# A change to a kernel

A Trainium2 kernel in Tile. Each change is traced through the code before it is run; then its result is given, and at the end why.

## The inputs

From the reference program:

~~~python
D_MODEL = 2048
BATCH = 1
SEQ = 512
DEPTH = 1
MIX_WIDTH = D_MODEL
MLA_WIDTH = D_MODEL // 2
HGRN_WIDTH = MIX_WIDTH - MLA_WIDTH
MLA_HEADS = 8
MLA_V_DIM = MLA_WIDTH // MLA_HEADS
MLA_NOPE_DIM = 128
MLA_ROPE_DIM = 64
MLA_Q_RANK = D_MODEL // 4
MLA_KV_RANK = D_MODEL // 8
ROPE_BASE = 10000.0
Q_BLOCK = 128
HGRN_HEADS = 8
HGRN_KEY_DIM = 128
HGRN_VAL_DIM = HGRN_WIDTH // HGRN_HEADS
HGRN_QK_WIDTH = HGRN_HEADS * HGRN_KEY_DIM
HGRN_CHUNK = 64
D_FF = 4 * D_MODEL
NORM_EPS = 1e-6
N_MOD = 6
IN_WIDTH = MLA_Q_RANK + MLA_KV_RANK + MLA_ROPE_DIM + 3 * HGRN_QK_WIDTH + 2 * HGRN_WIDTH
kernel_name = "hymba_mla_hgrn2_adaln_encoder_layer"
_drawn_inputs = setup_inputs
def setup_inputs(seed: int = 0) -> dict:
    key = jax.random.key(seed)
    ks = jax.random.split(key, 24)
    f32 = jnp.float32
    def nrm(k, shape, fan_in, s=1.0):
        return jax.random.normal(k, shape, f32) * (s * fan_in ** -0.5)
    def gain(k, shape):
        return 1.0 + 0.05 * jax.random.normal(k, shape, f32)
    offs = jax.random.randint(ks[2], (BATCH, 1), 0, 1024, dtype=jnp.int32)
    positions = (jnp.arange(SEQ, dtype=jnp.int32)[None, :] + offs).astype(jnp.int32)
    return {
        "x": jax.random.normal(ks[0], (BATCH, SEQ, D_MODEL), f32),
        "c": jax.random.normal(ks[1], (BATCH, D_MODEL), f32),
        "positions": positions,
        "w_mod": nrm(ks[3], (DEPTH, D_MODEL, N_MOD * D_MODEL), D_MODEL, 0.5),
        "b_mod": 0.01 * jax.random.normal(ks[4], (DEPTH, N_MOD * D_MODEL), f32),
        "pre_mix_g": gain(ks[5], (DEPTH, D_MODEL)),
        "post_mix_g": gain(ks[6], (DEPTH, D_MODEL)),
        "pre_mlp_g": gain(ks[7], (DEPTH, D_MODEL)),
        "post_mlp_g": gain(ks[8], (DEPTH, D_MODEL)),
        "w_in": nrm(ks[9], (DEPTH, D_MODEL, IN_WIDTH), D_MODEL),
        "q_norm_g": gain(ks[10], (DEPTH, MLA_Q_RANK)),
        "kv_norm_g": gain(ks[11], (DEPTH, MLA_KV_RANK)),
        "w_uq": nrm(ks[12], (DEPTH, MLA_Q_RANK, MLA_HEADS * (MLA_NOPE_DIM + MLA_ROPE_DIM)), MLA_Q_RANK),
        "w_ukv": nrm(ks[13], (DEPTH, MLA_KV_RANK, MLA_HEADS * (MLA_NOPE_DIM + MLA_V_DIM)), MLA_KV_RANK),
        "hgrn_norm_g": gain(ks[14], (DEPTH, HGRN_VAL_DIM)),
        "hgrn_lb_logits_fwd": 0.1 * jax.random.normal(ks[15], (DEPTH + 1, HGRN_QK_WIDTH), f32),
        "hgrn_lb_logits_bwd": 0.1 * jax.random.normal(ks[16], (DEPTH + 1, HGRN_QK_WIDTH), f32),
        "w_out": nrm(ks[17], (DEPTH, MIX_WIDTH, D_MODEL), MIX_WIDTH),
        "w_up": nrm(ks[18], (DEPTH, D_MODEL, D_FF), D_MODEL),
        "w_down": nrm(ks[19], (DEPTH, D_FF, D_MODEL), D_FF),
    }
def setup_inputs(seed=0):
    import zlib
    import numpy as np
    out = dict(_drawn_inputs(seed))
    spreads = {}
    factors = {'b_mod': 3.315,
     'post_mix_g': 3.703,
     'pre_mlp_g': 3.606,
     'post_mlp_g': 3.915,
     'q_norm_g': 8.0,
     'kv_norm_g': 8.0,
     'hgrn_norm_g': 17.537,
     'hgrn_lb_logits_fwd': 3.898,
     'hgrn_lb_logits_bwd': 4.306}
    for name, (base, spread) in spreads.items():
        noise = np.random.default_rng([zlib.crc32(name.encode()), seed]).standard_normal(out[name].shape)
        drawn = base * np.exp(spread * noise) if base else spread * noise
        out[name] = __import__('jax').numpy.asarray(drawn.astype(out[name].dtype))
    for name, factor in factors.items():
        out[name] = (out[name] * factor).astype(out[name].dtype)
    return out
~~~

## The kernel

This version passes the check below. Parts that the changes do not touch are left out, as marked.

~~~python
from contextlib import ExitStack
import numpy as np
import concourse.bass as bass
import concourse.tile as tile
from concourse import mybir
from concourse.masks import make_identity
from concourse._compat import with_exitstack
F32 = mybir.dt.float32
F32R = mybir.dt.float32r
I32 = mybir.dt.int32
U8 = mybir.dt.uint8
AF = mybir.ActivationFunctionType
ALU = mybir.AluOpType
AX = mybir.AxisListType
PSUM = bass.MemoryType.PSUM
DRAM = bass.MemoryType.DRAM
P = 128
S = 512
NT = S // P
D = 2048
KD = D // P
FF = 8192
HEADS = 8
EPS = 1e-6
O_Q, O_KV, O_HQ, O_FF, O_FB, O_HI, O_HG = 0, 512, 832, 1856, 2880, 3904, 4928
SM_SCALE = 192.0 ** -0.5
LEVELS = [1, 2, 4, 8, 16, 32, 64]
MAGIC = 12582912.0
PRI = 35
def _pieces(value, n):
    out, rest = [], np.float64(value)
    for _ in range(n):
        p = np.array([rest], np.float32)
        p.view(np.uint32)[:] &= np.uint32(0xFFFFF000)
        out.append(float(p[0]))
        rest = rest - np.float64(p[0])
    return out
@with_exitstack
def encoder_layer(ctx: ExitStack, tc: tile.TileContext, a, out):
    nc = tc.nc
    def pool(name, bufs=1, **kw):
        return tc.tile_pool(name=name, bufs=bufs, reuse_waits="tile", **kw)
    def ap(t, off, dims):
        return bass.AP(t.tensor, t.offset + off, [list(t.ap[0])] + [list(d) for d in dims])
    const = ctx.enter_context(pool("const"))
    stream = ctx.enter_context(pool("stream", 3))
    small = ctx.enter_context(pool("small", 2))
    banks = {}
    def psum(n_mm, n_sd):
        if banks:
            banks["ctx"].close()
        banks["ctx"] = ExitStack()
        banks["mm"] = banks["ctx"].enter_context(pool("mm", n_mm, space=PSUM))
        banks["sd"] = banks["ctx"].enter_context(pool("sd", n_sd, space=PSUM))
# ... lines 55 to 58 left out
    w_mod, w_in, w_uq, w_ukv = a["w_mod"][0], a["w_in"][0], a["w_uq"][0], a["w_ukv"][0]
    w_out, w_up, w_down = a["w_out"][0], a["w_up"][0], a["w_down"][0]
    x2_d = dram.tile([S, D], F32, name="x2_d")
    def mmt(name):
        return banks["mm"].tile([P, 512], F32, tag="mm", name=name)
    def sdt(name):
        return banks["sd"].tile([P, 512], F32, tag="sd", name=name)
    ident = const.tile([P, P], F32, name="ident")
    make_identity(nc, ident)
    ones = const.tile([P, P], F32, name="ones")
    nc.vector.memset(ones, 1.0)
    eps = const.tile([P, 1], F32, name="eps")
    nc.vector.memset(eps, EPS)
    cols = const.tile([P, 96], F32, name="cols")
    cols2 = const.tile([P, 38], F32, name="cols2")
    cond = const.tile([P, KD], F32, name="cond")
    lbA = const.tile([P, 16], F32, name="lbA")
    lbN = const.tile([P, 16], F32, name="lbN")
    lbB = const.tile([P, 16], F32, name="lbB")
    hgb = const.tile([P, P], F32, name="hgb")
    cosT = const.tile([P, NT, 64], F32, name="cosT")
    sinT = const.tile([P, NT, 64], F32, name="sinT")
    hs = const.tile([P, KD], F32, name="hs")
    hb = const.tile([P, KD], F32, name="hb")
    hs2 = const.tile([P, KD], F32, name="hs2")
    hb2 = const.tile([P, KD], F32, name="hb2")
    def rows(v, lo, hi):
        return v[0, lo * P:hi * P].rearrange("(r p) -> r p", p=P)
    with pool("setup") as sp:
        stc = sp.tile([P, KD], F32, name="stc")
        nc.scalar.dma_start(stc, a["c"][0].rearrange("(p k) -> p k", k=KD))
        th = sp.tile([P, KD], F32, name="cth")
# ... lines 91 to 96 left out
    def lower_bounds(sp):
        st2 = sp.tile([P, P], F32, name="st2")
# ... lines 99 to 105 left out
        lb = sp.tile([P, 16], F32, name="lb")
        mx = sp.tile([P, 16], F32, name="lmx")
        e0 = sp.tile([P, 16], F32, name="le0")
        e1 = sp.tile([P, 16], F32, name="le1")
# ... lines 110 to 124 left out
    def rope_tables(sp):
        posi = sp.tile([P, NT], I32, name="posi")
        nc.scalar.dma_start(posi, a["positions"][0].rearrange("(t p) -> p t", p=P), allow_slow_non_contiguous=True)
        ifq = sp.tile([P, 32], F32, name="ifq")
        nc.scalar.dma_start(ifq, a["inv_freq"][0:1, :].partition_broadcast(P)[:, 0, :])
        posf = sp.tile([P, NT], F32, name="posf")
        nc.vector.tensor_copy(posf, posi)
        ang = sp.tile([P, NT, 32], F32, name="ang")
        nh = sp.tile([P, NT, 32], F32, name="nh")
        nl = sp.tile([P, NT, 32], F32, name="nl")
# ... lines 135 to 147 left out
        s1 = sp.tile([P, NT, 32], F32, name="s1")
        nc.scalar.activation(s1, ang, AF.Sin)
        sh = sp.tile([P, NT, 32], F32, name="shalf")
# ... lines 151 to 156 left out
    def load(pieces, nk, w, own=None):
        raw = own() if own else stream.tile([P, 1024], F32, tag="raw", name="raw", bufs=4)
        v = raw[:, :nk * w].rearrange("p (k n) -> p k n", k=nk)
        off = 0
        for src, n in pieces:
            dst = v[:, :, off:off + n]
            if src.shape[1] != nk:
                dst = dst[:, 0].rearrange("p (g c) -> p g c", g=2)
            nc.sync.dma_start(dst, src)
            off += n
        return raw, v
    def split(raw, n):
        H = stream.tile([P, 1024], F32R, tag="wH", name="wH")
        nc.scalar.copy(H[:, :n], raw[:, :n])
        L = stream.tile([P, 1024], F32R, tag="wL", name="wL", bufs=2)
        nc.vector.tensor_tensor(L[:, :n], raw[:, :n], H[:, :n].bitcast(F32), ALU.subtract)
        return H, L
    def wslice(w, k0, nk, c0, n):
        return w[k0 * P:(k0 + nk) * P, c0:c0 + n].rearrange("(k p) n -> p k n", p=P)
    def chunk(pieces, nk, w):
        with tc.high_priority(offset=PRI):
            raw, _ = load(pieces, nk, w)
            H, L = split(raw, nk * w)
        return [t[:, :nk * w].rearrange("p (k n) -> p k n", k=nk) for t in (H, L)]
    def mm3(o, s_h, s_l, m_h, m_l, first, last):
        nc.tensor.matmul(o, s_h, m_h, start=first, stop=False)
        nc.tensor.matmul(o, s_h, m_l, start=False, stop=False)
        nc.tensor.matmul(o, s_l, m_h, start=False, stop=last)
    def hl(h_out, l_out, src):
        nc.scalar.copy(h_out, src)
        nc.vector.tensor_tensor(l_out, src, h_out.bitcast(F32), ALU.subtract)
    def rstd(r, ss, n):
        nc.scalar.activation(r, ss, AF.Sqrt, bias=eps[:, 0:1], scale=1.0 / n)
        nc.vector.reciprocal(r, r)
    def interleave(units, n):
        for _ in range(n):
            if units:
                units.pop(0)()
    def mod_block(accs, spans, fin, own=None, pri=PRI):
# ... lines 196 to 198 left out
        def source(k0, nk):
            rows_ = w_mod.rearrange("(p k) n -> p k n", k=KD)[:, k0:k0 + nk]
            if nk > 1 or len(spans) == 1:
                return [(rows_[:, :, col:col + n], n) for col, n in spans]
            (c0, n), (c1, _) = spans
            return [(rows_[:, 0, c0:c0 + 2 * (c1 - c0)].rearrange("p (g c) -> p g c", g=2)[:, :, 0:n], 2 * n)]
        def step(c):
            def run():
                with tc.high_priority(offset=pri):
                    _, v = load(source(nk * c, nk), nk, w, own)
                    for k in range(nk):
                        kt = nk * c + k
                        if kt == 0:
                            st["acc"] = accs.tile([P, 1024], F32, tag="modacc", name="modacc", bufs=2)
                            nc.vector.tensor_scalar(st["acc"][:, :w], v[:, k, :], cond[:, 0:1], None, ALU.mult)
                        else:
                            nc.vector.scalar_tensor_tensor(st["acc"][:, :w], v[:, k, :], cond[:, kt:kt + 1],
                                                           st["acc"][:, :w], ALU.mult, ALU.add)
            return run
        def end():
            with tc.high_priority(offset=pri):
                fin(st["acc"])
        return [step(c) for c in range(KD // nk)] + [end]
    def to_cols(h_b, h_s, b_b, b_s, g):
        def fin(acc):
            ps = sdt("modc")
            n = h_b.shape[-1]
            for j in range(2 * n):
                nc.tensor.matmul(ps[:, j:j + 1], acc[:, j * P:(j + 1) * P], ones[:, 0:1], start=True, stop=True)
            nc.vector.tensor_tensor(h_b, ps[:, 0:n], b_b, ALU.add)
            nc.vector.tensor_tensor(h_s, ps[:, n:2 * n], b_s, ALU.add)
            nc.vector.scalar_tensor_tensor(h_s, h_s, 1.0, g, ALU.add, ALU.mult)
        return fin
    def to_row(dst, col, gv, gcol):
        def fin(acc):
            for o in (0, 512):
                bb = gp.tile([P, 512], F32, tag="modb", name="modb", bufs=1)
                nc.sync.dma_start(bb, a["b_mod"][0:1, col + o:col + o + 512].partition_broadcast(P)[:, 0, :])
                gb = gp.tile([P, 512], F32, tag="modg", name="modg", bufs=1)
                nc.sync.dma_start(gb, gv[0:1, gcol + o:gcol + o + 512].partition_broadcast(P)[:, 0, :])
                ps = sdt("modr")
                nc.tensor.matmul(ps, ones, acc[:, o:o + 512], start=True, stop=True)
                d = dst[:, o:o + 512]
                nc.vector.tensor_tensor(d, ps, bb, ALU.add)
                nc.vector.tensor_tensor(d, d, gb, ALU.mult)
        return fin
    def blk(t, i):
        return t[:, 4 * i:4 * i + 4]
    with ExitStack() as ph:
        hp = ph.enter_context(pool("hp"))
        hH = hp.tile([P, KD, S], F32R, name="hH")
        hL = hp.tile([P, KD, S], F32R, name="hL")
        hg = ph.enter_context(pool("hg"))
        masks = hg.tile([P, len(LEVELS), P], U8, name="masks")
        gt_t = {}
        def q_tile():
            return hg.tile([P, S], F32, tag="q", name="q", bufs=2)
        def z_tile():
            return hg.tile([P, 2, S], F32, tag="z", name="z", bufs=2)
        def v_tile():
            return hg.tile([P, NT, 256], F32, tag="v", name="v", bufs=2)
        def pair_pieces(kind, p, k0, nk):
            o1, o2 = (O_HQ, O_FF) if kind == "qf" else (O_FB, O_HI)
            return [(wslice(w_in, k0, nk, o1 + 256 * p, 256), 256), (wslice(w_in, k0, nk, o2 + 256 * p, 256), 256)]
        def group_pieces(gid, k0, nk):
            kind, p = gid
            if kind == "hg":
                return [(wslice(w_in, k0, nk, O_HG + 512 * p, 512), 512)], 512
            if kind == "ql":
                return [(wslice(w_in, k0, nk, O_Q, 512), 512)], 512
            if kind == "kv":
                return [(wslice(w_in, k0, nk, O_KV, 320), 320)], 320
            return pair_pieces(kind, p, k0, nk), 512
        def bank_mms(gid, n, o, kt, H, L, k, first, last):
            kind = gid[0]
            if kind in ("hg", "ql", "kv"):
                w = 320 if kind == "kv" else 512
                ts_ = slice(n * P, (n + 1) * P)
                mm3(o[:, :w], hH[:, kt, ts_], hL[:, kt, ts_], H[:, k, :], L[:, k, :], first, last)
            elif kind == "qf" or n < 2:
                ns = slice(n * P, (n + 1) * P)
                mm3(o, H[:, k, ns], L[:, k, ns], hH[:, kt, :], hL[:, kt, :], first, last)
            else:
                for t in (2 * n - 4, 2 * n - 3):
                    ts_ = slice(t * P, (t + 1) * P)
                    ov = o[:, (t % 2) * 256:(t % 2) * 256 + 256]
                    mm3(ov, hH[:, kt, ts_], hL[:, kt, ts_], H[:, k, 256:512], L[:, k, 256:512],
                        first and t % 2 == 0, last and t % 2 == 1)
        def group_mms(gid, pss, kt, H, L, k, first, last):
            for n in range(4):
                bank_mms(gid, n, pss[n], kt, H, L, k, first, last)
        def run_block(gid, k0, k1, units, per, steps=(), rate=0.0):
            credit = 0.0
            pss = [mmt(f"g{gid[0]}{gid[1]}_{n}") for n in range(4)]
            for kt in range(k0, k1, 2):
                pcs, w = group_pieces(gid, kt, 2)
                H, L = chunk(pcs, 2, w)
                interleave(units, per)
                for n in range(4):
                    for k in range(2):
                        bank_mms(gid, n, pss[n], kt + k, H, L, k, kt + k == k0, kt + k == k1 - 1)
                    credit += rate / 4
                    if credit >= 1:
                        credit -= 1
                        advance(steps)
            return pss
        def start_block(gid, k0, k1, units, per, tiles):
            hl_ = []
            for kt in range(k0, k1, 2):
                pcs, w = group_pieces(gid, kt, 2)
                hl_.append(chunk(pcs, 2, w))
                interleave(units, per)
            for n, d in enumerate(acc_dst(gid, tiles)):
                ps = mmt(f"s{gid[0]}_{n}")
                for kt in range(k0, k1):
                    H, L = hl_[(kt - k0) // 2]
                    bank_mms(gid, n, ps, kt, H, L, kt % 2, kt == k0, kt == k1 - 1)
                with tc.high_priority(offset=PRI):
                    if k0 == 0:
                        nc.scalar.copy(d, ps)
                    else:
                        nc.vector.tensor_tensor(d, d, ps, ALU.add)
        def acc_dst(gid, tiles):
            kind = gid[0]
            if kind == "hg":
                return [tiles[gid][:, t, :] for t in range(NT)]
            if kind == "qf":
                q0, q1, z0, z1 = tiles[gid]
                return [q0, q1, z0[:, 0, :], z1[:, 0, :]]
            z0, z1, v = tiles[gid]
            return [z0[:, 1, :], z1[:, 1, :], v[:, 0:2, :].rearrange("p a b -> p (a b)"),
                    v[:, 2:4, :].rearrange("p a b -> p (a b)")]
        def evac_direct(gid, pss, tiles):
            d = acc_dst(gid, tiles)
            ctx_ = tc.high_priority(offset=PRI)
            ctx_.__enter__()
            for n in range(4):
                if gid[0] == "qf" and n >= 2 or gid[0] == "bi" and n < 2:
                    nc.scalar.activation(d[n], pss[n], AF.Tanh, scale=0.5)
                else:
                    nc.scalar.copy(d[n], pss[n])
            ctx_.__exit__(None, None, None)
        def hgrn_head(hd, q, z, v, j, gate, raw):
            w = wk
            if raw:
                nc.scalar.activation(z, z, AF.Tanh, scale=0.5)
            KR = w.tile([P, 2, S], F32, tag="KR", name="KR")
            QP = w.tile([P, 2, S], F32, tag="QP", name="QP")
# ... lines 347 to 350 left out
            M = w.tile([P, S], F32, tag="M", name="M", bufs=2)
            nc.vector.tensor_tensor(M, KR[:, 0, :], KR[:, 1, :], ALU.add)
            def merged(t, h):
                return ap(t, 0, [[2 * h, S // (2 * h)], [S + h, 2], [1, h]])
            def take(h):
                M = w.tile([P, S], F32, tag="M", name="M", bufs=2)
                nc.scalar.copy(M.rearrange("p (x b i) -> p x b i", b=2, i=h), merged(KR, h))
                return M
            yield
            A = w.tile([P, NT, S], F32, tag="A", name="A")
            Adiag = ap(A, 0, [[S + P, NT], [1, P]])
            ps = sdt("hd")
            for t in range(NT):
                ts_ = slice(t * P, (t + 1) * P)
                nc.tensor.matmul(ps[:, ts_], M[:, ts_], q[:, ts_], start=True, stop=True)
            nc.scalar.copy(Adiag, ps.rearrange("p (t s) -> p t s", t=NT))
            M = take(1)
# ... lines 368 to 371 left out
            for h in LEVELS + [128, 256]:
                if h < 128:
                    ps = sdt("hl")
                    for t in range(NT):
                        ts_ = slice(t * P, (t + 1) * P)
                        nc.tensor.matmul(ps[:, ts_], M[:, ts_],
                                         ap(QP, t * P, [[2 * h, P // (2 * h)], [S + h, 2], [1, h]]),
                                         start=True, stop=True)
                elif h == 128:
                    ps = sdt("h128")
                    for t in range(0, NT, 2):
                        for b in range(2):
                            src, dst = (t, t + 1) if b == 0 else (t + 1, t)
                            o = ps[:, (t + b) * P:(t + b + 1) * P]
                            nc.tensor.matmul(o, KR[:, b, src * P:(src + 1) * P], QP[:, 1 - b, dst * P:(dst + 1) * P],
                                             start=True, stop=True)
                else:
                    for b in range(2):
                        ps = sdt("h256")
# ... lines 391 to 396 left out
                if h < 256:
                    kv, qv = merged(KR, h), merged(QP, h)
                    if h == 1:
                        KRE.tensor_tensor(kv, kv, ap(z, 1, [[2, np_], [S - 1, 2], [0, 1]]), ALU.mult)
                    else:
                        KRE.tensor_tensor(kv, kv, ap(T, 1, [[2, np_], [nblk - 1, 2], [0, h]]), ALU.mult)
                    Mn = take(2 * h) if h < 64 else None
                    if h == 1:
                        for d in range(2):
                            qh = QP[:, 1 - d, 1 - d::2]
                            nc.vector.tensor_tensor(qh, qh, z[:, d, d::2], ALU.mult)
                    else:
                        nc.vector.tensor_tensor(qv, qv, ap(T, nblk + 1, [[2, np_], [nblk - 1, 2], [0, h]]), ALU.mult)
                if h < 128:
                    odd = LEVELS.index(h) % 2
                    T2 = w.tile([P, 3, np_], F32, tag=f"T{2 + odd}", name="T2")
                    if h == 64:
                        gv = gate[:, :, (hd % 4) * P:(hd % 4 + 1) * P]
                        sg = w.tile([P, S], F32, tag="M", name="sg", bufs=2).rearrange("p (t e) -> p t e", t=NT)
# ... lines 416 to 419 left out
                    if h == 1:
                        zv = z.rearrange("p d (x i) -> p d x i", i=2)
                        nc.gpsimd.tensor_tensor(T2[:, 0:2, :], zv[:, :, :, 0], zv[:, :, :, 1], ALU.mult)
                        nc.gpsimd.tensor_tensor(T2[:, 2, :], zv[:, 0, :, 0], zv[:, 0, :, 1], ALU.mult)
                    else:
                        nc.gpsimd.tensor_tensor(T2, ap(T, 0, [[nblk, 3], [2, np_]]), ap(T, 1, [[nblk, 3], [2, np_]]),
                                                ALU.mult)
                    T = T2
# ... lines 428 to 430 left out
                    M = Mn
# ... lines 432 to 440 left out
            r_t = w.tile([P, S], F32, tag="M", name="rt", bufs=2).rearrange("p (t e) -> p t e", t=NT)
            ss = small.tile([P, NT], F32, tag="ss", name="ss")
# ... lines 443 to 450 left out
            for t in range(NT):
                nc.tensor.transpose(ps[:, t * P:(t + 1) * P], r_t[:, t, :], ident)
            hl(recH[:, :, hd, :], recL[:, :, hd, :], ps.rearrange("p (t s) -> p t s", t=NT))
            yield
        def hgrn_pair(p, tiles, raw):
            q0, q1, z0, z1 = tiles[("qf", p)]
            v = tiles[("bi", p)][2]
            g = [hgrn_head(2 * p + j, q, z, v, j, gt_t[p // 2], raw) for j, (q, z) in enumerate(((q0, z0), (q1, z1)))]
            for _ in range(11):
                next(g[0])
                yield
            for a in g[0]:
                next(g[1])
                yield
            yield from g[1]
        def advance(steps):
            for _ in steps:
                return
        def pair_tiles(kind, p, tiles):
            if kind == "qf":
                tiles[("qf", p)] = [q_tile(), q_tile(), z_tile(), z_tile()]
            else:
                tiles[("bi", p)] = tiles[("qf", p)][2:] + [v_tile()]
        tiles = {}
        with pool("start", side="right") as stp:
            xn = stp.tile([P, NT, D], F32, name="xn")
            diag = stp.tile([P, NT, P], F32, name="diag")
            ss = small.tile([P, NT], F32, tag="ssl", name="ssx")
            def mraw():
                return stp.tile([P, 1024], F32, tag="mraw", name="mraw", bufs=4)
            bounds = [0, 2, 4, 8, 12, 16]
            mod = []
            for i in range(5):
                k0, k1 = bounds[i], bounds[i + 1]
                w = (k1 - k0) * P
                ks = slice(k0, k1)
                mod.append(mod_block(hg, [(P * k0, w), (2048 + P * k0, w)],
                                     to_cols(hb[:, ks], hs[:, ks], b_sa[:, ks], b_ca[:, ks], g_mix[:, ks]), mraw,
                                     PRI if i else 0))
            ahead = [u for m in mod[1:] for u in m]
            pers = [3, 4, 2, 2, 0]
            cuts = [0, 2, 4, 6, 8]
            for t in range(NT):
                nc.sync.dma_start(xn[:, t, :], x_d[t * P:(t + 1) * P, :])
                for u in mod[0][cuts[t]:cuts[t + 1]]:
                    u()
# ... lines 497 to 515 left out
            g0 = hg.tile([P, NT, 512], F32, tag="gate", name="gate", bufs=2)
# ... lines 517 to 520 left out
            g1 = hg.tile([P, NT, 512], F32, tag="gate", name="gate", bufs=2)
            gt_t[1] = g1
            order = [("hg", 0), ("qf", 0), ("bi", 0)]
            res = [banks["mm"].tile([P, 512], F32, tag="res", name=f"res{t}", bufs=4) for t in range(NT)]
            for i in range(5):
                k0, k1 = bounds[i], bounds[i + 1]
                with tc.high_priority(offset=PRI):
                    for kt in range(k0, k1):
                        ps = sdt("xT")
                        for t in range(NT):
                            pt, xs = ps[:, t * P:(t + 1) * P], xn[:, t, kt * P:(kt + 1) * P]
                            if i == 0:
                                nc.tensor.matmul(pt, xs, diag[:, t, :], start=True, stop=True)
                            else:
                                nc.tensor.transpose(pt, xs, ident)
                        hv = stp.tile([P, S], F32, tag="hv", name="hv", bufs=2)
# ... lines 537 to 542 left out
                for kt in range(k0, k1, 2):
                    pcs, w = group_pieces(("hg", 1), kt, 2)
                    H, L = chunk(pcs, 2, w)
# ... lines 546 to 550 left out
            mk = stream.tile([P, 1024], F32, tag="raw", name="mkraw", bufs=4)
            mv = mk[:, :len(LEVELS) * P].bitcast(I32).rearrange("p (l t) -> p l t", l=len(LEVELS))
            nc.sync.dma_start(mv, a["masks"].rearrange("l s t -> s l t"))
            nc.gpsimd.tensor_copy(masks, mv)
            for t in range(NT):
                nc.scalar.copy(g1[:, t, :], res[t])
        psum(5, 3)
        with pool("trig", side="right") as tp:
            lower_bounds(tp)
            rope_tables(tp)
        recp = ctx.enter_context(pool("recp", side="right"))
        recH = recp.tile([P, NT, 8, P], F32R, name="recH")
        recL = recp.tile([P, NT, 8, P], F32R, name="recL")
# ... lines 564 to 569 left out
        KRE = nc.vector
        RATE = {'qf': 1.75, 'bi': 1.25, 'kv': 1, 'ql': 2}
        PER = {'qf': 0, 'bi': 2, 'kv': 1}
        steps = hgrn_pair(0, tiles, True)
        for p in range(1, 4):
            for kind in ("qf", "bi"):
                gid = (kind, p)
                pss = run_block(gid, 0, KD, units, PER[kind], steps, RATE[kind])
                pair_tiles(kind, p, tiles)
                evac_direct(gid, pss, tiles)
            for _ in steps:
                pass
# ... lines 582 to 584 left out
        krr = small.tile([P, NT, 64], F32, tag="krr", name="krr", bufs=1)
        def to_features(dst, dH, dL, gain, kt):
            ps = sdt("latT")
            for t in range(NT):
                nc.tensor.transpose(ps[:, t * P:(t + 1) * P], dst[t][:, kt * P:(kt + 1) * P], ident)
            nc.scalar.activation(dH[:, kt, :], ps, AF.Copy, scale=gain[:, kt:kt + 1])
            nc.vector.scalar_tensor_tensor(dL[:, kt, :], ps, gain[:, kt:kt + 1], dH[:, kt, :].bitcast(F32),
                                           ALU.mult, ALU.subtract)
        def last_pair(pair):
            yield from pair
            wk_ctx.close()
            front = fr_ctx.enter_context(pool("front", side="right"))
            for n, k in (("kvH", 2), ("kvL", 2), ("qlH", 4), ("qlL", 4)):
                lat[n] = front.tile([P, k, S], F32R, name=n)
            for kt in range(2):
                to_features(lat["kv"], lat["kvH"], lat["kvL"], gkv, kt)
                yield
        steps = last_pair(steps)
        for gid, w, rate in ((("kv", 0), 256, RATE["kv"]), (("ql", 0), 512, RATE["ql"])):
            pss = run_block(gid, 0, KD, units, PER["kv"], steps, rate)
            if w == 256:
                t4 = v_tile()
                dst = [t4[:, t, :] for t in range(NT)]
            else:
                t2 = [z_tile(), z_tile()]
                dst = [t2[t // 2][:, t % 2, :] for t in range(NT)]
            lat[gid[0]] = dst
            ss = small.tile([P, NT], F32, tag="ssl", name="ssl")
            with tc.high_priority(offset=PRI):
                for t in range(NT):
                    nc.scalar.activation(dst[t], pss[t][:, :w], AF.Square, accum_out=ss[:, t:t + 1])
                    if w == 256:
                        nc.vector.tensor_copy(krr[:, t, :], pss[t][:, 256:320])
                rstd(ss, ss, w)
                for t in range(NT):
                    nc.vector.tensor_scalar(dst[t], pss[t][:, :w], ss[:, t:t + 1], None, ALU.mult)
        for _ in steps:
            pass
        kvH, kvL, qlH, qlL = (lat[n] for n in ("kvH", "kvL", "qlH", "qlL"))
        for kt in range(4):
            to_features(lat["ql"], qlH, qlL, gq, kt)
        interleave(units, len(units))
    attp = ctx.enter_context(pool("attp"))
    atH = attp.tile([P, NT, 8, P], F32R, name="atH")
    atL = attp.tile([P, NT, 8, P], F32R, name="atL")
    with ExitStack() as ph:
        rop = ph.enter_context(pool("rop"))
        QS = rop.tile([P, HEADS, S], F32R, name="QS")
        KS = rop.tile([P, S], F32R, name="KS")
        KX = rop.tile([P, S], F32R, name="KX")
        def rotate(dst, src, t, n, tmp):
            c = cosT[:, t, :][:, None, :].broadcast_to([P, n, 64])
            nc.vector.tensor_tensor(dst, src, c, ALU.mult)
            for o in (0, 32):
                s_ = sinT[:, t, o:o + 32][:, None, :].broadcast_to([P, n, 32])
                nc.vector.tensor_tensor(tmp[:, :, o:o + 32], src[:, :, 32 - o:64 - o], s_, ALU.mult)
            nc.vector.tensor_tensor(dst, dst, tmp, ALU.add)
        hd_p = ph.enter_context(pool("heads", 2))
        wts, qk, vv, pt_t, pe_t = {}, {}, {}, {}, {}
        def kv_weights(pp):
            wts["kv", pp] = [t.rearrange("p k (h b c) -> p k h b c", h=2, b=2)
                             for t in chunk([(wslice(w_ukv, 0, 2, 512 * pp, 512), 512)], 2, 512)]
        def q_weights(pp):
            with tc.high_priority(offset=PRI):
                raw = stream.tile([P, 1024], F32, tag="raw", name="raw", bufs=4)
                rv = raw.rearrange("p (k h c) -> p k h c", k=4, h=2)
                src = w_uq.rearrange("(k p) (h c) -> p k h c", p=P, c=192)
                for j in range(2):
                    nc.sync.dma_start(rv[:, :, j, :], src[:, :, 2 * pp + j, 0:P])
                wts["q", pp] = [t.rearrange("p (k h c) -> p k h c", k=4, h=2) for t in split(raw, 1024)]
        def project_q(hd):
            pp, j = hd // 2, hd % 2
            if j == 0:
                q_weights(pp)
            qwH, qwL = wts["q", pp]
            ps = mmt("qnp")
            for kt in range(4):
                mm3(ps, qwH[:, kt, j, :], qwL[:, kt, j, :], qlH[:, kt, :], qlL[:, kt, :], kt == 0, kt == 3)
            qH = hd_p.tile([P, S], F32R, tag="qH", name="qH")
            qL = hd_p.tile([P, S], F32R, tag="qL", name="qL")
            hl(qH, qL, ps)
            qk["q", hd] = (qH, qL)
        def project_kv(hd):
            pp, j = hd // 2, hd % 2
            if j == 0:
                kv_weights(pp)
            kvwH, kvwL = wts["kv", pp]
            ps = mmt("knp")
            for kt in range(2):
                mm3(ps, kvwH[:, kt, j, 0, :], kvwL[:, kt, j, 0, :], kvH[:, kt, :], kvL[:, kt, :], kt == 0, kt == 1)
            kH = hd_p.tile([P, S], F32R, tag="kH", name="kH")
            kL = hd_p.tile([P, S], F32R, tag="kL", name="kL")
            hl(kH, kL, ps)
            qk["k", hd] = (kH, kL)
            if j == 0:
                vH = hd_p.tile([P, NT, 256], F32R, tag="vH", name="vH")
                vL = hd_p.tile([P, NT, 256], F32R, tag="vL", name="vL")
                for t2 in range(2):
                    ps = mmt("vp")
                    for t in (2 * t2, 2 * t2 + 1):
                        ts_ = slice(t * P, (t + 1) * P)
                        o = ps[:, (t % 2) * 256:(t % 2) * 256 + 256]
                        for kt in range(2):
                            mm3(o, kvH[:, kt, ts_], kvL[:, kt, ts_], kvwH[:, kt, :, 1, :], kvwL[:, kt, :, 1, :],
                                kt == 0, kt == 1)
                    hl(vH[:, 2 * t2:2 * t2 + 2, :], vL[:, 2 * t2:2 * t2 + 2, :],
                       ps.rearrange("p (a b) -> p a b", a=2))
                vv[pp] = (vH, vL)
        project_kv(0)
        rqb = hd_p.tile([P, 2, HEADS, 2, 64], F32, tag="pH", name="rqb", bufs=1)
        rqt = hd_p.tile([P, 2, HEADS, 64], F32, tag="pL", name="rqt", bufs=1)
        ps = sdt("krT")
        for t in range(NT):
            rkb = hd_p.tile([P, S], F32, tag="pe", name="rkb")
            rk = rkb[:, 0:P].rearrange("p (a b) -> p a b", a=2)
            tmp = rkb[:, P:P + 64].rearrange("p (a b) -> p a b", a=1)
            rotate(rk[:, 0:1, :], krr[:, t:t + 1, :], t, 1, tmp)
            nc.vector.tensor_copy(rk[:, 1, :], rk[:, 0, :])
            nc.tensor.transpose(ps[:, t * P:(t + 1) * P], rk.rearrange("p a b -> p (a b)"), ident)
        hl(KS, KX, ps)
        pss = [mmt(f"qr{t}") for t in range(NT)]
        for k0 in range(0, 4, 2):
            src = w_uq[k0 * P:(k0 + 2) * P, :].rearrange("(k p) (h c) -> p k h c", p=P, c=192)
            with tc.high_priority(offset=PRI):
                raw = stream.tile([P, 1024], F32, tag="raw", name="raw", bufs=4)
                rv = raw.rearrange("p (k h c) -> p k h c", k=2, h=HEADS)
                for k in range(2):
                    nc.sync.dma_start(rv[:, k], src[:, k, :, 128:192])
                H, L = split(raw, 1024)
            for k in range(2):
                kt = k0 + k
                for t in range(NT):
                    ts_ = slice(t * P, (t + 1) * P)
                    mm3(pss[t], qlH[:, kt, ts_], qlL[:, kt, ts_], H[:, k * 512:(k + 1) * 512],
                        L[:, k * 512:(k + 1) * 512], kt == 0, kt == 3)
        for t in range(NT):
            rq = rqb[:, t % 2]
            tmp = rqt[:, t % 2]
            rotate(rq[:, :, 0, :], pss[t].rearrange("p (h c) -> p h c", h=HEADS), t, HEADS, tmp)
            nc.scalar.copy(rq[:, :, 1, :], rq[:, :, 0, :])
            for g in range(2):
                ps = sdt("qrT")
                for h in range(4):
                    nc.tensor.transpose(ps[:, h * P:(h + 1) * P],
                                        rq[:, 4 * g + h].rearrange("p a b -> p (a b)"), ident)
                pv = ps.rearrange("p (h s) -> p h s", h=4)
                dst = QS[:, 4 * g:4 * g + 4, t * P:(t + 1) * P]
                nc.scalar.copy(dst, pv)
                nc.vector.tensor_tensor(dst[64:128], pv[64:128], dst[64:128].bitcast(F32), ALU.subtract)
        def scores(hd, t):
            (qH, qL), (kH, kL) = qk["q", hd], qk["k", hd]
            ts_ = slice(t * P, (t + 1) * P)
            ps = sdt("sc")
            mm3(ps, qH[:, ts_], qL[:, ts_], kH, kL, True, False)
            nc.tensor.matmul(ps, QS[:, hd, ts_], KS, start=False, stop=False)
            nc.tensor.matmul(ps, QS[0:64, hd, ts_], KX[0:64, :], start=False, stop=True)
            st = small.tile([P, 4], F32, tag="sm", name="sm", bufs=4)
            nc.vector.reduce_max(st[:, 0:1], ps, axis=AX.X)
            nc.vector.tensor_scalar(st[:, 1:2], st[:, 0:1], -SM_SCALE, None, ALU.mult)
            pe = hd_p.tile([P, S], F32, tag="pe", name="pe")
            nc.scalar.activation(pe, ps, AF.Exp, bias=st[:, 1:2], scale=SM_SCALE, accum_out=st[:, 2:3])
            nc.vector.reciprocal(st[:, 3:4], st[:, 2:3])
            nc.vector.tensor_scalar(pe, pe, st[:, 3:4], None, ALU.mult)
            pe_t[hd, t] = pe
        def flip(hd, t):
            if t == 0:
                pt_t[hd] = (hd_p.tile([P, NT, S], F32R, tag="pH", name="pH", bufs=1),
                            hd_p.tile([P, NT, S], F32R, tag="pL", name="pL", bufs=1))
            pH, pL = pt_t[hd]
            pe = pe_t.pop((hd, t))
            pt = mmt("pT")
            for k in range(NT):
                nc.tensor.transpose(pt[:, k * P:(k + 1) * P], pe[:, k * P:(k + 1) * P], ident)
            ts_ = slice(t * P, (t + 1) * P)
            hl(pH[:, :, ts_], pL[:, :, ts_], pt.rearrange("p (k s) -> p k s", k=NT))
        def weigh(hd):
            pp, j = hd // 2, hd % 2
            vH, vL = vv[pp]
            pH, pL = pt_t.pop(hd)
            ps = mmt("av")
            for k in range(NT):
                mm3(ps, vH[:, k, j * P:(j + 1) * P], vL[:, k, j * P:(j + 1) * P], pH[:, k, :], pL[:, k, :],
                    k == 0, k == NT - 1)
            hl(atH[:, :, hd, :], atL[:, :, hd, :], ps.rearrange("p (t s) -> p t s", t=NT))
        project_q(0)
        for hd in range(HEADS + 1):
            if hd < HEADS:
                scores(hd, 0)
            if hd:
                flip(hd - 1, 2)
            if hd < HEADS:
                scores(hd, 1)
            if hd:
                flip(hd - 1, 3)
            if hd < HEADS:
                scores(hd, 2)
            if hd:
                weigh(hd - 1)
            if hd < HEADS:
                flip(hd, 0)
                scores(hd, 3)
                if hd + 1 < HEADS:
                    project_q(hd + 1)
                    project_kv(hd + 1)
                flip(hd, 1)
    fr_ctx.close()
    def cat(kt):
        return (atH, atL, kt) if kt < 8 else (recH, recL, kt - 8)
    gp = ctx.enter_context(pool("gp"))
    G = gp.tile([P, D], F32, name="G")
    with ExitStack() as ph:
        wo = ph.enter_context(pool("wo"))
        GA = wo.tile([P, D], F32, name="GA")
        mix = wo.tile([P, NT, D], F32, name="mix")
        ssm = small.tile([P, NT, 4], F32, tag="ssm", name="ssm", bufs=1)
        units = []
        for i in range(2):
            c = 2 * 2048 + 1024 * i
            units += mod_block(gp, [(c, 1024)], to_row(GA[:, 1024 * i:1024 * i + 1024], c, a["post_mix_g"], 1024 * i))
        kts = list(range(8, 16)) + list(range(8))
        def project_out(c, toks, per):
            pss = {t: mmt(f"wo{t}") for t in toks}
            for i in range(0, KD, 2):
                H, L = chunk([(wslice(w_out, kts[i], 2, 512 * c, 512), 512)], 2, 512)
                interleave(units, per)
                for t in toks:
                    for k in range(2):
                        cH, cL, kk = cat(kts[i] + k)
                        mm3(pss[t], cH[:, t, kk, :], cL[:, t, kk, :], H[:, k, :], L[:, k, :],
                            i + k == 0, i + k == KD - 1)
            cs = slice(512 * c, 512 * c + 512)
            for t in toks:
                jk = wo.tile([P, S], F32, tag="jk", name="jk", bufs=1)
                nc.scalar.activation(jk, pss[t], AF.Square, accum_out=ssm[:, t, c:c + 1])
                nc.vector.tensor_tensor(mix[:, t, cs], pss[t], GA[:, cs], ALU.mult)
        def residual(t):
            xr = wo.tile([P, D], F32, tag="xr", name="xr", bufs=2)
            nc.sync.dma_start(xr, x_d[t * P:(t + 1) * P, :])
            m = mix[:, t, :]
            r = small.tile([P, 2], F32, tag="r2", name="r2")
            nc.vector.reduce_sum(r[:, 0:1], ssm[:, t, :], axis=AX.X)
            rstd(r[:, 0:1], r[:, 0:1], D)
            nc.vector.scalar_tensor_tensor(m, m, r[:, 0:1], xr, ALU.mult, ALU.add)
            nc.sync.dma_start(x2_d[t * P:(t + 1) * P, :], m)
            nc.scalar.activation(xr, m, AF.Square, accum_out=r[:, 1:2])
            rstd(r[:, 1:2], r[:, 1:2], D)
            nc.vector.tensor_scalar(xr, m, r[:, 1:2], None, ALU.mult)
            for g in range(4):
# ... lines 833 to 835 left out
                hv = wo.tile([P, S], F32, tag="hv2", name="hv2", bufs=2)
                for k in range(4):
                    kt = 4 * g + k
                    ks = slice(k * P, (k + 1) * P)
                    if k % 2:
                        nc.scalar.activation(hv[:, ks], ps[:, ks], AF.Identity, scale=hs2[:, kt:kt + 1],
                                             bias=hb2[:, kt:kt + 1])
                    else:
                        nc.vector.tensor_scalar(hv[:, ks], ps[:, ks], hs2[:, kt:kt + 1], hb2[:, kt:kt + 1],
                                                ALU.mult, ALU.add)
                cH, cL, kk = cat(4 * g)
                hl(cH[:, t, kk:kk + 4, :], cL[:, t, kk:kk + 4, :], hv.rearrange("p (k s) -> p k s", k=4))
        for c in range(3):
            project_out(c, range(NT), 3)
# ... lines 850 to 853 left out
    with ExitStack() as ph:
        ml = ph.enter_context(pool("ml"))
        y = ml.tile([P, NT, D], F32, name="y")
# ... lines 857 to 860 left out
        NG = FF // 512
        def up(g, halves=((0, 4),)):
            pss = [mmt(f"up{n}") for n in range(4)]
            for t0, t1 in halves:
                for k0 in range(0, KD, 2):
                    H, L = chunk([(wslice(w_up, k0, 2, 512 * g, 512), 512)], 2, 512)
                    interleave(units, 1 if g > 1 else 0)
                    for n in range(4):
                        ns = slice(n * P, (n + 1) * P)
                        o = pss[n][:, t0 * P:t1 * P]
                        for k in range(2):
                            cH, cL, kk = cat(k0 + k)
                            mm3(o, H[:, k, ns], L[:, k, ns], cH[:, t0:t1, kk, :], cL[:, t0:t1, kk, :],
                                k0 + k == 0, k0 + k == KD - 1)
            uH = ml.tile([P, 4, S], F32R, tag="uH", name="uH", bufs=2)
            uL = ml.tile([P, 4, S], F32R, tag="uL", name="uL", bufs=2)
            for n in range(4):
                r = ml.tile([P, S], F32, tag="relu", name="relu", bufs=2)
                nc.scalar.activation(r, pss[n], AF.Relu)
                nc.vector.tensor_tensor(r, r, r, ALU.mult)
                hl(uH[:, n, :], uL[:, n, :], r)
            return uH, uL
        def down(g, u):
            uH, uL = u
            for c in range(4):
                pss = [mmt(f"dn{t}") for t in range(NT)]
                for k0 in range(0, 4, 2):
                    H, L = chunk([(wslice(w_down, 4 * g + k0, 2, 512 * c, 512), 512)], 2, 512)
                    for t in range(NT):
                        ts_ = slice(t * P, (t + 1) * P)
                        for k in range(2):
                            mm3(pss[t], uH[:, k0 + k, ts_], uL[:, k0 + k, ts_], H[:, k, :], L[:, k, :],
                                k0 + k == 0, k0 + k == 3)
                for t in range(NT):
                    yv = y[:, t, 512 * c:512 * c + 512]
                    if g == 0:
                        nc.scalar.copy(yv, pss[t])
                    else:
                        nc.vector.tensor_tensor(yv, yv, pss[t], ALU.add)
        def down_last(g, u):
            uH, uL = u
            held = []
            for i in range(8):
                c, k0 = i // 2, 2 * (i % 2)
                with tc.high_priority(offset=PRI):
                    raw, _ = load([(wslice(w_down, 4 * g + k0, 2, 512 * c, 512), 512)], 2, 512)
                    dH, dL = (atH, atL) if i < 4 else (recH, recL)
                    o = (i % 4) * 1024
                    H = ap(dH, o, [[1, 1024]])
                    L = ap(dL, o, [[1, 1024]])
                    hl(H, L, raw)
                held.append((ap(dH, o, [[512, 2], [1, 512]]), ap(dL, o, [[512, 2], [1, 512]])))
            for t in range(NT):
                ts_ = slice(t * P, (t + 1) * P)
                xr = ml.tile([P, D], F32, tag="x2r", name="x2r")
                nc.sync.dma_start(xr, x2_d[t * P:(t + 1) * P, :])
                r = small.tile([P, 6], F32, tag="r6", name="r6")
                for c in range(4):
                    cs = slice(512 * c, 512 * c + 512)
                    ps = mmt(f"dl{t}")
                    for k in range(4):
                        H, L = held[2 * c + k // 2]
                        mm3(ps, uH[:, k, ts_], uL[:, k, ts_], H[:, k % 2, :], L[:, k % 2, :], k == 0, k == 3)
                    yv = y[:, t, cs]
                    nc.vector.tensor_tensor(yv, yv, ps, ALU.add)
                    jk = ml.tile([P, S], F32, tag="relu", name="yjk", bufs=2)
# ... lines 927 to 930 left out
                for c in range(4):
                    cs = slice(512 * c, 512 * c + 512)
                    nc.vector.scalar_tensor_tensor(y[:, t, cs], y[:, t, cs], r[:, 0:1], xr[:, cs], ALU.mult, ALU.add)
                    nc.sync.dma_start(out[t * P:(t + 1) * P, cs], y[:, t, cs])
        prev = up(0, ((0, 2), (2, 4)))
        for g in range(1, NG):
# ... lines 937 to 940 left out
_INS = ["x", "c", "positions", "w_mod", "b_mod", "pre_mix_g", "post_mix_g", "pre_mlp_g", "post_mlp_g", "w_in",
        "q_norm_g", "kv_norm_g", "w_uq", "w_ukv", "hgrn_norm_g", "hgrn_lb_logits_fwd", "hgrn_lb_logits_bwd",
        "w_out", "w_up", "w_down"]
def _constants():
    s = np.arange(P)[:, None]
    t = np.arange(P)[None, :]
    masks = np.stack([((s // h) ^ 1) == (t // h) for h in LEVELS]).astype(np.int32)
    inv_freq = (10000.0 ** (-np.arange(32) / 32.0)).astype(np.float32)
    return {"masks": masks, "inv_freq": inv_freq[None, :]}
def build(nc, shapes):
    aps = {n: nc.dram_tensor(f"in_{n}_dram", s, mybir.dt.from_np(np.dtype(d)), kind="ExternalInput").ap()
           for n, (s, d) in shapes.items()}
    out = nc.dram_tensor("out_0_dram", (1, S, D), F32, kind="ExternalOutput").ap()
    with tile.TileContext(nc) as tc:
        encoder_layer(tc, aps, out[0])
def kernel(**inputs):
    import concourse.bacc as bacc
    from concourse.bass_utils import run_bass_kernel_spmd
    arrays = {n: np.ascontiguousarray(inputs[n]) for n in _INS}
    arrays.update(_constants())
    nc = bacc.Bacc("TRN2", target_bir_lowering=False, num_devices=1)
    build(nc, {n: (v.shape, v.dtype) for n, v in arrays.items()})
    r = run_bass_kernel_spmd(nc, [{f"in_{n}_dram": v for n, v in arrays.items()}], core_ids=[0])
    return r.results[0]["out_0_dram"]
~~~

## The check

Each version is built for the chip and then run in the instruction-level simulator with its race detector on. The run must end, and the outputs must be finite and agree with the reference within bounds. A version can fail by a data race, a semaphore race, a deadlock, NaN or inf, wrong values, a read of memory that it has not written, or a refusal by the build. The simulator fills memory that was never written with NaN and refuses most reads of bytes that still belong to an earlier tile. Tile gives a tile its slot at its first write; tiles of one tag take their slots in the order in which the code first writes them, while other ready work may be reordered; a deadlock over slots is found when the kernel is built. The race detector takes semaphore waits and drains, with what follows from them, as order. Queue order serves between TensorE's matmuls and transposes, except in the row-tile case below; on another engine it does not order a compute instruction's write after an earlier compute instruction's read, whatever the distance. It also counts as data races, when nothing orders them, two engines on one PSUM bank and 32-partition quadrant, reads included; two matmuls from different row tiles of one tiling mode into one bank and quadrant; and two Pool instructions in which different Q7 cores both read or both write the same 16 partitions, the cores being counted from each operand's start partition. A wait on an engine's compute instruction covers its earlier compute instructions. Most reads of SBUF or PSUM bytes last written under another tensor's name are refused, padding included.

## Change 1, to the kernel above

~~~diff
--- before.py
+++ after.py
@@ -702,7 +702,8 @@
             nc.vector.tensor_copy(rk[:, 1, :], rk[:, 0, :])
             nc.tensor.transpose(ps[:, t * P:(t + 1) * P], rk.rearrange("p a b -> p (a b)"), ident)
         hl(KS, KX, ps)
-        pss = [mmt(f"qr{t}") for t in range(NT)]
+        project_q(0)
+        qrw = []
         for k0 in range(0, 4, 2):
             src = w_uq[k0 * P:(k0 + 2) * P, :].rearrange("(k p) (h c) -> p k h c", p=P, c=192)
             with tc.high_priority(offset=PRI):
@@ -710,17 +711,17 @@
                 rv = raw.rearrange("p (k h c) -> p k h c", k=2, h=HEADS)
                 for k in range(2):
                     nc.sync.dma_start(rv[:, k], src[:, k, :, 128:192])
-                H, L = split(raw, 1024)
-            for k in range(2):
-                kt = k0 + k
-                for t in range(NT):
-                    ts_ = slice(t * P, (t + 1) * P)
-                    mm3(pss[t], qlH[:, kt, ts_], qlL[:, kt, ts_], H[:, k * 512:(k + 1) * 512],
-                        L[:, k * 512:(k + 1) * 512], kt == 0, kt == 3)
+                qrw.append(split(raw, 1024))
         for t in range(NT):
+            pq = mmt(f"qr{t}")
+            ts_ = slice(t * P, (t + 1) * P)
+            for kt in range(4):
+                H, L = qrw[kt // 2]
+                ks = slice((kt % 2) * 512, (kt % 2) * 512 + 512)
+                mm3(pq, qlH[:, kt, ts_], qlL[:, kt, ts_], H[:, ks], L[:, ks], kt == 0, kt == 3)
             rq = rqb[:, t % 2]
             tmp = rqt[:, t % 2]
-            rotate(rq[:, :, 0, :], pss[t].rearrange("p (h c) -> p h c", h=HEADS), t, HEADS, tmp)
+            rotate(rq[:, :, 0, :], pq.rearrange("p (h c) -> p h c", h=HEADS), t, HEADS, tmp)
             nc.scalar.copy(rq[:, :, 1, :], rq[:, :, 0, :])
             for g in range(2):
                 ps = sdt("qrT")
@@ -766,7 +767,6 @@
                 mm3(ps, vH[:, k, j * P:(j + 1) * P], vL[:, k, j * P:(j + 1) * P], pH[:, k, :], pL[:, k, :],
                     k == 0, k == NT - 1)
             hl(atH[:, :, hd, :], atL[:, :, hd, :], ps.rearrange("p (t s) -> p t s", t=NT))
-        project_q(0)
         for hd in range(HEADS + 1):
             if hd < HEADS:
                 scores(hd, 0)
~~~

### Trace

1. The diff, hunk by hunk.
 - Hunk 1: `pss = [mmt(f"qr{t}") ...]` goes; `project_q(0)` now stands before the rope weights, with `qrw = []`. It touches tags `raw`, `wH`, `wL` (pool `stream`), `mm` (PSUM), `qH`, `qL` (pool `heads`).
 - Hunk 2: `qrw.append(split(raw, 1024))` keeps both weight splits. The matmuls move into the `t` loop, with one bank `pq = mmt(f"qr{t}")` per `t`; `H[:, ks]`, `L[:, ks]` replace the former slices. `rotate` reads `pq`.
 - Hunk 3: `project_q(0)` leaves its place before the `hd` loop.

2. Indices of the regrouped matmuls. For `kt` = 0: `qrw[0]`, `ks` = 0:512. For `kt` = 1: `qrw[0]`, 512:1024. For `kt` = 2: `qrw[1]`, 0:512. For `kt` = 3: `qrw[1]`, 512:1024. The old code used `k0 + k` with `H[:, k * 512:(k + 1) * 512]`, so each `kt` meets the same weight rows. Each operand is `[128, 512]` F32R in SBUF and the output is one 2 KiB bank. Values are unaltered here.

3. PSUM accumulation. `mm3(pq, ..., kt == 0, kt == 3)` starts at `kt` = 0 and stops at `kt` = 3, twelve matmuls with a single start into a bank that no other open group uses. The Trainium skill's PSUM page says that the first matmul of a group clears the bank's written bits and later ones add. `pq` is one tile, so no second group clears it. Closed by `kt == 0` being true once per tile.

4. Data of the moved `project_q(0)`. It reads `qlH`, `qlL`, which the previous phase wrote through `to_features(lat["ql"], qlH, qlL, gq, kt)`, before this code. It reads weights that `q_weights(0)` loads itself, and writes `qk["q", 0]`, read first in `scores(0, 0)`. `hd_p` has 2 buffers for `qH`; `project_q(1)` takes the second. Nothing is read before its write.

5. Slots of the split tags. The definitions are `H = stream.tile(..., tag="wH", name="wH")` in `pool("stream", 3)`, thus three slots, and `L = stream.tile(..., tag="wL", name="wL", bufs=2)`, thus two slots. How many `wL` tiles are live at once in the new order?
 - `project_kv(0)`: `j` = 0, so `kv_weights(0)` calls `chunk`, one `wH`, one `wL`; call them kv0. They are kept in `wts["kv", 0]`.
 - `project_q(0)`: `q_weights(0)` calls `split`, giving q0, kept in `wts["q", 0]`.
 - rope loop, `k0` = 0: `split` gives r0. `k0` = 2: `split` gives r1.
 So the first writes to `wL` come in the order kv0, q0, r0, r1.

6. When does kv0's `wL` fall free? Its readers are `project_kv(0)` and, since `pp, j = hd // 2, hd % 2`, also `project_kv(1)` with `pp` = 0, `j` = 1: `kvwH, kvwL = wts["kv", pp]` and `mm3(ps, kvwH[:, kt, j, 0, :], kvwL[:, kt, j, 0, :], ...)`. That call stands in the `hd` loop at `hd` = 0. So kv0 stays live until then.

7. When does q0's `wL` fall free? `project_q(1)` has `pp` = 0, `j` = 1, so it makes no new weights and reads `qwL[:, kt, j, :]` of q0. It too stands in the `hd` loop at `hd` = 0. So q0 stays live until then.

8. At r0, therefore, both `wL` slots are occupied: kv0 in one, q0 in the other. The first write of r0's L, `nc.vector.tensor_tensor(L[:, :n], raw[:, :n], H[:, :n].bitcast(F32), ALU.subtract)`, needs a slot that only the last matmuls of `project_kv(1)` or `project_q(1)` release.

9. Can those matmuls be scheduled ahead of r0, being ready otherwise? `project_q(1)` needs q0, `qlH`, `qlL`: all there. Its output, however, is `ps = mmt("qnp")`, a tile of tag `mm`; `project_kv(1)` writes `mmt("knp")`, same tag. Tiles of one tag are first written in code order. In that order `qr0` comes before both, since `pq = mmt(f"qr{t}")` stands above the `hd` loop.

10. What does the first write of `qr0` need? Its first `mm3` at `kt` = 0 begins with `s_h, m_h`, where `m_h` is r0's H. H of r0 takes the third `wH` slot (kv0, q0, r0), so even that first matmul can be written with H alone. So `qr0`'s tile may get its slot before r0's L exists, and step 9 must be carried further: does the order then let `qnp` of head 1 through?

11. Tag `mm` runs on: `qr0`, `qr1`, `qr2`, `qr3`, then `pT` from `flip(0, 0)`, then `qnp` and `knp` of head 1. First, the second matmul of `qr0`, `nc.tensor.matmul(o, s_h, m_l, start=False, stop=False)`, reads r0's L, so `qr0` cannot be finished. Even if `qr1` to `qr3` were begun with their first matmuls, `flip(0, 0)` stands in front: its `pT` is written by transposing `pe`, which `scores(0, 0)` makes from `QS[:, hd, ts_]`.

12. `QS` is written by `nc.scalar.copy(dst, pv)` from the transposes of `rq`, which `rotate` fills from `pq` after all twelve matmuls. Those include every L read of r0 and r1. The cycle closes: r0's L waits for a `wL` slot; the slot waits for `project_q(1)` or `project_kv(1)`; their `mm` tiles wait behind `pT` of `flip(0, 0)`; that waits for `scores(0, 0)`; that waits for `QS`; that waits for r0's L.

13. Did the former order escape this? There the `wL` order was kv0, r0, r1, q0. kv0 held one slot; r0 took the second and fell free after its own matmuls on `pss[t]`; r1 took it next and fell free likewise; q0 came last. At most two were live together, equal to `bufs=2`. The moved `project_q(0)` is what makes the third, and holding r0 with r1 through the `t` loop makes a fourth.

14. The `wH` tag: kv0, q0, r0 fill three slots, and r1's H would be the fourth, with r0's H needed until `qr3`'s matmuls. By the same reasoning kv0 and q0 cannot release, and `qr0` at `kt` = 2 needs r1's H. This is a second cycle of the same kind.

15. The `raw` tag has `bufs=4`; its tiles fall free after `split` reads them. With r0's L never written, raw of r0 stays live, but that adds nothing decisive. `rqb`, `rqt` stay in tags `pH`, `pL` as before.

16. Weighing. Indices, groups and operands are sound. The `wL` cycle uses printed lines only, does not depend on schedule, and is met when the kernel is built, since slots are settled there. No later fault of value or race would be reached. The forecast is a deadlock over slots of tag `wL`, found at r0's low part.

Verdict before the run: it deadlocks (chance of passing: 3 in 100).

### Result

The version deadlocked.

~~~text
DeadlockException: Deadlock detected!
Tile wH_5930 (needed by I-5931, InstTensorCopy from kernel.py::170) is waiting for a slot of tag 'wH' (without tag= or offset=, a tile's tag is its name) of pool 'stream' (bufs=3); all of that tag's slots are held by wH_5816, wH_5899, wH_5923.
Tile wL_5925 (needed by I-5926, InstTensorTensor from kernel.py::172) is waiting for a slot of tag 'wL' (without tag= or offset=, a tile's tag is its name) of pool 'stream' (bufs=2); all of that tag's slots are held by wL_5818, wL_5901.
Tile raw_6543 (needed by I-6544, InstDMACopy from kernel.py::653) is waiting for a slot of tag 'raw' (without tag= or offset=, a tile's tag is its name) of pool 'stream' (bufs=4); all of that tag's slots are held by raw_5920, raw_5927, raw_6248, raw_6272.
If the tiles on a line above must be live at the same time, raise bufs= for their tag or give some of them another tag.
  line 962, in kernel: build(nc, {n: (v.shape, v.dtype) for n, v in arrays.items()})
  line 954, in build: with tile.TileContext(nc) as tc:
~~~

## Trying a fix

Steps 8, 12 and 14 found this: `wL_5925` is r0's low part against two held slots, and `wH_5930` is r1's high part against three. The repair must keep both rope splits outside these tags; `atH` and `atL` stand unused until `weigh(0)`.

~~~diff
--- before.py
+++ after.py
@@ -712,5 +712,8 @@
                 for k in range(2):
                     nc.sync.dma_start(rv[:, k], src[:, k, :, 128:192])
-                qrw.append(split(raw, 1024))
+                H = ap(atH, k0 * 512, [[1, 1024]])
+                L = ap(atL, k0 * 512, [[1, 1024]])
+                hl(H, L, raw)
+                qrw.append((H, L))
         for t in range(NT):
             pq = mmt(f"qr{t}")
~~~

Only kv0 and q0 then remain in `wH` and `wL`, within three and two slots, and both rope raws fall free after `hl`. `k0 * 512` gives offsets 0 and 1024, disjoint and inside 4096 elements; no space is added. The new risk is the later overwrite by `weigh`, which Tile must hold behind the rope matmuls, and earlier first writes of `atH` and `atL` over the previous phase's memory. `down_last` already uses such views. Chance of passing: 90 in 100.

The patched version passed the check.

The run confirms that both tag shortages are gone and that Tile accepts the rope parts in `atH` and `atL`; it passed the check, though not on a chip. The patch cures the fault. Moving both rope splits out of the tags is one repair, not the only one, as the "must" before the run has it: the message also offers a larger `bufs` for tags whose tiles must live together. The early `project_q(0)` and one bank per `t` are kept. The rope splits now wait for whatever earlier tile held the memory of `atH` and `atL`. `weigh(0)` overwrites them only after `scores`, which already needs the rope results.

## Why change 1 failed

The deciding rule, first writes of one tag in code order, is stated with the check: a slot's release can itself wait behind a tile of another tag. In the first kernel `project_q(0)` came after the rope matmuls, so the low part of each rope split was released before `q_weights(0)` took its `wL` slot, and at most two `wL` tiles were live.

On a chip. The build stops while the instructions are being ordered, so no program exists and nothing reaches a chip.

The trace in hindsight. The forecast was right, by the real cause. Steps 5 to 8 and 12 decided it for `wL`. The message's first line confirms the full `wH` tag of step 14, but not a second cycle that stands by itself. r0's high part is held because its matmuls stand behind those that need r0's low part. The patched version has neither shortage, since its rope parts leave both tags.

Step 2 is false in "Each operand is `[128, 512]` F32R"; the stationary `qlH[:, kt, ts_]` is 128 by 128, only the moving slice is 512 wide. Step 12 is too wide in "every L read of r0 and r1": the twelve matmuls of one `pq` hold only that `t`'s four L reads, which are enough for the cycle. Step 14 does not prove its cycle: with r0's low part written, the `kt` = 0 and 1 matmuls of `qr1` to `qr3` need nothing of r1, so given free `mm` banks they could run ahead of the rest of `qr0` and free r0's H.

The result bears out step 10: the first rope H did get its slot. The `raw` shortage is listed as well, as a consequence, as step 15 held. No step rested on left-out lines.

To carry over. When a change moves a weight load ahead of others that share its tags, or keeps several splits alive through a loop, list the first writes of each tag in code order with the last reader of each tile, and compare the live count with `bufs`. Then check whether the reader that frees a slot itself waits, through another tag's order, for the tile that needs the slot.
